# A change to a kernel

A Trainium2 kernel in raw Bass. Each change is traced through the code before it is run; then its result is given, and at the end why.

## The inputs

From the reference program:

~~~python
D_MODEL = 1024
BATCH = 1
SEQ = 1024
DEPTH = 1
CHUNK = 64
Q_BLOCK = 128
MEM_LEN = 256
EPS = 1e-6
MLA_HEADS = 4
MLA_Q_RANK = 256
MLA_KV_RANK = 128
MLA_NOPE = 64
MLA_ROPE = 32
MLA_V = 128
ROPE_THETA = 10000.0
FOX_HEADS = 4
FOX_DIM = 64
CHK_HEADS = 4
CHK_DIM = 64
CHK_LEFT = 8
BAND = (CHK_LEFT + 1) * CHUNK
REL_MAX = 128
REL_SIZE = (CHUNK - 1) + REL_MAX + 1
A_WIDTH = MLA_HEADS * MLA_V
B_WIDTH = FOX_HEADS * FOX_DIM
C_WIDTH = CHK_HEADS * CHK_DIM
MIX_WIDTH = A_WIDTH + B_WIDTH + C_WIDTH
IN_SIZES = (MLA_Q_RANK, MLA_KV_RANK, MLA_ROPE,
            B_WIDTH, B_WIDTH, B_WIDTH, FOX_HEADS,
            C_WIDTH, C_WIDTH, C_WIDTH)
IN_WIDTH = sum(IN_SIZES)
IN_SPLIT_POINTS = tuple(int(v) for v in np.cumsum(IN_SIZES)[:-1])
CROSS_HEADS = 4
CROSS_DIM = 128
CROSS_WIDTH = CROSS_HEADS * CROSS_DIM
FFN_HIDDEN = ((-(-(8 * D_MODEL) // 3) + 255) // 256) * 256
DEPTH_2 = 2
N_A = DEPTH_2 // 2
N_B = DEPTH_2 - N_A
EXPAND = 2
A_WIDTH_2 = EXPAND * D_MODEL
def setup_inputs(seed=0):
    out = dict(first_inputs(seed))
    for name, value in second_inputs(seed + 1).items():
        if name != "x":
            out[name + "_2"] = value
    return out
def setup_inputs(seed=0):
    import zlib
    import numpy as np
    out = dict(_drawn_inputs(seed))
    spreads = {}
    factors = {'norm_cross': 8.0,
     'norm_mem': 8.0,
     'norm_g_2': 4.283,
     'ada_b_2': 3.867,
     'a_scale_2': 3.146,
     'kv_norm_g_2': 8.0,
     'kv_ada_b_2': 8.0,
     'b_sinks_2': 50.548,
     'rel_bias_2': 3.385}
    for name, (base, spread) in spreads.items():
        noise = np.random.default_rng([zlib.crc32(name.encode()), seed]).standard_normal(out[name].shape)
        drawn = base * np.exp(spread * noise) if base else spread * noise
        out[name] = jnp.asarray(drawn.astype(out[name].dtype))
    for name, factor in factors.items():
        out[name] = (out[name] * factor).astype(out[name].dtype)
    return out
~~~

## The kernel

This version passes the check below. Parts that the changes do not touch are left out, as marked.

~~~python
from contextlib import ExitStack
import numpy as np
import concourse.bass as bass
from concourse import mybir
F32 = mybir.dt.float32
F32R = mybir.dt.float32r
BF16 = mybir.dt.bfloat16
ALU = mybir.AluOpType
ACT = mybir.ActivationFunctionType
AX = mybir.AxisListType
P = 128
D = 1024
T = 1024
NK = D // P
HALF = 512
QT = T // P
# ... lines 17 to 19 left out
HEADS = 4
NOPE, ROPE, MLA_DV = 64, 32, 128
HD = 64
FFN_TILES = 22
HID = 4
FFN_GROUPS = FFN_TILES // HID
FFN_REST = FFN_TILES - HID * FFN_GROUPS
POOL_GROUPS = 4
# ... lines 28 to 37 stand in the diff
S_V = 12
S_UKV = 24
S_UQ = S_UKV + 1
S_WO = S_UQ + 1
# ... lines 42 to 49 left out
S_BIN = S_KV + 2
S_BOUT = S_BIN + 16
BOUT_STRIPS = NK
N_STRIPS = S_BOUT + 2 * BOUT_STRIPS
# ... lines 54 to 61 left out
C_ID, C_ONE, C_CNT, C_EPS = 0, P, 2 * P, 2 * P + 64
# ... lines 63 to 65 left out
def build(nc, dram, out):
    ctx = ExitStack()
    with ctx:
        def sem(name):
            return ctx.enter_context(nc.semaphore(name))
        def sb(name, shape, dt=F32):
            return ctx.enter_context(nc.sbuf_tensor(name, shape, dt))
        def shared(tensors):
            with ExitStack() as phase:
                return [phase.enter_context(nc.sbuf_tensor(n, s, d)) for n, s, d in tensors]
# ... lines 76 to 87 left out
        shift_out = sb("shift_out", [P, 2])
        final_eps = sb("final_eps", [P, 8])
        raw = sb("raw", [P, 2, D])
        split_hi = sb("split_hi", [P, 2, 8, P], F32R)
        split_lo = sb("split_lo", [P, 2, 8, P], F32R)
        ident, ones = cf[:, C_ID:C_ID + P], cf[:, C_ONE:C_ONE + P]
# ... lines 94 to 96 left out
        sinks = sink_row[:, :]
        def col(name, i=0, n=1):
            return cols[:, COLS[name] + i:COLS[name] + i + n]
        mla_q, mla_k, mla_v, q_hi, q_lo = shared([
            ("mla_q", [P, HEADS, T], F32), ("mla_k", [P, HEADS, T], F32), ("mla_v", [P, QT, HALF], F32),
            ("q_hi", [P, 2, T], F32R), ("q_lo", [P, 2, T], F32R)])
# ... lines 103 to 109 stand in the diff
        (mem_k, mem_v, vbc, chk_bias, aug_q, aug_k, sq, sq_sum, rms, fox_q, fox_k, chk_q, chk_k) = shared([
            ("mem_k", [P, HEADS, MEM], F32), ("mem_v", [P, 2, HALF], F32), ("vbc", [P, QT, HALF], F32),
            ("chk_bias", [P, HEADS, CHK_SPAN], F32), ("aug_q", [P, T], BF16), ("aug_k", [P, T], BF16),
            ("sq", [P, T], F32), ("sq_sum", [P, T], F32), ("rms", [P, T], F32),
            ("fox_q", [P, 2, T], F32), ("fox_k", [P, 2, T], F32), ("chk_q", [P, 2, T], F32),
            ("chk_k", [P, 2, T], F32)])
        (_, _, _, _, _, _, _, _, mem_raw, mem_hi, mem_lo) = shared([
# ... lines 117 to 120 left out
        (_, _, cross_q, p2, pt2, osb2, sq2, sq_sum2, rms2) = shared([
# ... lines 122 to 124 left out
        (act_hi, act_lo, gated, ada_raw, ada_acc, rms3) = shared([
            ("act_hi", [P, HID, T], F32R), ("act_lo", [P, HID, T], F32R), ("gated", [P, 2, T], F32),
            ("ada_raw", [P, 3, 2 * D], F32), ("ada_acc", [P, 2 * D], F32), ("rms3", [P, T], F32)])
        (_, sq3, sq_sum3, sq4, sq_sum4, rms4, rms_end) = shared([
            ("w11", [P, 2 * HID + 2, T], F32), ("sq3", [P, T], F32), ("sq_sum3", [P, T], F32),
            ("sq4", [P, T], F32), ("sq_sum4", [P, T], F32), ("rms4", [P, T], F32),
            ("rms_end", [P, T], F32)])
        (p_hi, p_lo, y_hi, y_lo, sz, pool_a, pool_b) = shared([
# ... lines 133 to 140 stand in the diff
            ("out_sb", [P, NK, T], F32)])
        ps = ctx.enter_context(nc.psum_tensor("ps", [P, 8 * HALF], F32))
        def bank(b, n=HALF, at=0):
# ... lines 144 to 149 left out
        swa_vec_d = nc.dram_tensor("swa_vec_d", [SWA_HEADS, P, SWA_VEC], F32, kind="Internal").ap()
        x_spill_d = nc.dram_tensor("x_spill_d", [P, NK - KEPT, T], F32, kind="Internal").ap()
        raw_loaded = [sem(f"raw_loaded{r}") for r in range(2)]
        hi_split = sem("hi_split")
# ... lines 154 to 178 left out
            "cact_ready", "ada_summed", "ada_cols", "ada_read", "ada_ready"))
        ada_loaded = [sem(f"ada_loaded{r}") for r in range(3)]
        pool_pad, pool_u, pool_p, pool_phi, pool_plo, pool_sz = (sem(n) for n in (
# ... lines 182 to 189 stand in the diff
        shift_hi, shift_split, shift_done, shift_read, unscaled_read = (sem(n) for n in (
            "shift_hi", "shift_split", "shift_done", "shift_read", "unscaled_read"))
        out_scaled, out_dve, out_pool = sem("out_scaled"), sem("out_dve"), sem("out_pool")
        def need(eng, semaphore, value):
            if not isinstance(value, int) or value > 0:
                eng.wait_ge(semaphore, value)
        def strip_split(eng, s, i=0, per=0):
            eng.wait_ge(split_ready[s % 2], s // 2 + 1 + (per // 2) * i)
        def strip_through(eng, s, i=0, per=0):
            eng.wait_ge(strip_done[s % 2], s // 2 + 1 + (per // 2) * i)
        def rows(ap):
            return ap.bitcast(F32)
        def lane(name):
            return {s: sem(f"{name}_{s}") for s in ("squared", "added", "summed", "root", "rstd")}
# ... lines 204 to 222 left out
                act.wait_ge(n["sem"]["added"], n["added"] + k - 1)
            act.activation(n["sq"] if k else n["sq_sum"], n["src"](k), ACT.Square, scale=scale).then_inc(n["sem"]["squared"], 1)
        def norm_add(dve, n, k):
            dve.wait_ge(n["sem"]["squared"], n["squared"] + k + 1)
            if k >= 2:
                dve.wait_ge(n["sem"]["added"], n["added"] + k - 1)
            dve.tensor_tensor(n["sq_sum"], n["sq_sum"], n["sq"], ALU.add).then_inc(n["sem"]["added"], 1)
# ... lines 230 to 233 left out
                pe.wait_ge(n["sem"]["added"], n["added"] + n["nk"] - 1)
            else:
                pe.wait_ge(n["sem"]["squared"], n["squared"] + 1)
# ... lines 237 to 242 left out
            mm.then_inc(n["sem"]["summed"], 1)
        def norm_root(act, n, floor=None):
            act.wait_ge(n["sem"]["summed"], n["done"] + 1)
            out, src = (n["rms"], n["stat"]) if n["columns"] is None else (norm_cols(n), n["columns"])
            act.activation(out, src, ACT.Sqrt, bias=eps if floor is None else floor, scale=1.0 / (n["nk"] * P))\
               .then_inc(n["sem"]["root"], 1)
        def norm_inverse(dve, n):
            dve.wait_ge(n["sem"]["root"], n["done"] + 1)
            out = n["rms"] if n["columns"] is None else norm_cols(n)
            dve.reciprocal(out, out).then_inc(n["sem"]["rstd"], 1)
        def norm_diagonal(dve, n):
# ... lines 254 to 256 left out
            dve.tensor_tensor(diag, ident.unsqueeze(1).to_broadcast([P, tiles, P]),
                              norm_cols(n).unsqueeze(2).to_broadcast([P, tiles, P]), ALU.mult).then_inc(n["sem"]["rstd"], 1)
        def norm_spread(pe, n):
            pe.wait_ge(n["sem"]["rstd"], n["inverse"] + 2)
# ... lines 261 to 266 left out
        def norm_rows_ready(eng, n):
            eng.wait_ge(norm_rows, n["spread"] + 1)
        def norm_rstd_ready(eng, n):
            eng.wait_ge(n["sem"]["rstd"], n["inverse"] + 1)
        def split_plan(order, src, hi, lo, gain, shift=None, norm=None, tmp=None):
# ... lines 272 to 288 left out
        def split_scale(dve, p, k):
            i = p["at"][k]
            dve.wait_ge(norm_lo, p["split"] + i - 1)
            dve.scalar_tensor_tensor(out=p["tmp"][:, i % 2, :], in0=p["src"](k), scalar=p["gain"](k), in1=p["norm"]["rms"],
                                     op0=ALU.mult, op1=ALU.mult).then_inc(norm_scaled, 1)
        def split_low(dve, p, k):
            i = p["at"][k]
            dve.wait_ge(norm_hi, p["split"] + i + 1)
            hi = rows(p["hi"](k))
            if p["norm"]:
                dve.scalar_tensor_tensor(out=p["lo"](k), in0=p["tmp"][:, i % 2, :], scalar=p["shift"](k), in1=hi,
                                         op0=ALU.add, op1=ALU.subtract).then_inc(norm_lo, 1)
            else:
                dve.scalar_tensor_tensor(out=p["lo"](k), in0=p["src"](k), scalar=p["gain"](k), in1=hi,
                                         op0=ALU.mult, op1=ALU.subtract).then_inc(norm_lo, 1)
# ... lines 304 to 310 left out
        def split_there(eng, p, k=None):
            eng.wait_ge(norm_lo, p["split"] + (len(p["order"]) if k is None else p["at"][k] + 1))
# ... lines 313 to 342 left out
        def product(pe, acc, slot, pieces, width=T, before=None, free=None, start=True, stop=True):
            spans = [(a, min(a + HALF, width)) for a in range(0, width, HALF)]
            for j, (w, hi, lo) in enumerate(pieces):
                if before:
                    before(j)
                first, last = start and j == 0, stop and j == len(pieces) - 1
# ... lines 349 to 380 left out
        def reached(eng, a, what, n):
            if n > 0:
                eng.wait_ge(a[what], a["base"][what] + n)
# ... lines 384 to 425 left out
        def batch_copied(eng, a, b):
            kind, n, _ = a["batches"][b]
# ... lines 428 to 491 left out
        def attention_dve(dve, a, link):
            units, per = a["units"], a["per"]
            def maximum(u):
# ... lines 495 to 502 left out
                dve.tensor_tensor_reduce(unit_probs(a, u), s, unit["bias"], 1.0, -3.0e38,
                                         ALU.add, ALU.max, rowmax[:, u:u + 1]).then_inc(a["biased"], 1)
            def floor(u):
                unit = units[u]
                if unit["bias"] is not None:
                    a["n_biased"] += 1
                    reached(dve, a, "biased", a["n_biased"])
                    dve.tensor_scalar(negmax[:, u:u + 1], rowmax[:, u:u + 1], -3.0e38 if unit["sink"] is None else unit["sink"],
                                      -1.0, ALU.max, ALU.mult).then_inc(a["max_ready"], 1)
# ... lines 512 to 517 left out
            def sink(g):
# ... lines 519 to 521 left out
                dve.tensor_tensor(rinv[:, u0:u1], sinks[:, s0:s0 + per], negmax[:, u0:u1], ALU.add).then_inc(a["sink_arg"], 1)
# ... lines 523 to 541 left out
            def finish_group(g):
# ... lines 543 to 546 left out
                if f["gate"] is None:
                    reached(dve, a, "o_hi", g + 1)
                    dve.tensor_tensor(f["lo"](g), turned, rows(f["hi"](g)), ALU.subtract).then_inc(a["o_mid"], 1)
# ... lines 550 to 553 left out
            def split_gated(g):
                f = a["finish"]
                reached(dve, a, "o_hi", g + 1)
                dve.tensor_tensor(f["lo"](g), gtmp[:, :].rearrange("p (f q) -> p f q", q=P), rows(f["hi"](g)),
                                  ALU.subtract).then_inc(a["o_lo"], 1)
# ... lines 559 to 580 left out
        def attention_act(act, a):
            units, per = a["units"], a["per"]
            def exponential(u):
# ... lines 584 to 588 left out
                act.activation(p, unit_scores(a, u) if unit["bias"] is None else p, ACT.Exp,
                               bias=negmax[:, u:u + 1], accum_out=rowsum[:, u:u + 1]).then_inc(a["exp_done"], 1)
# ... lines 591 to 600 left out
            def finish_group(g):
# ... lines 602 to 608 left out
                act.copy(f["hi"](g), src).then_inc(a["o_hi"], 1)
# ... lines 610 to 622 left out
        def unit(scores, n, values, bias=None, sink=None, sink_index=None):
            return dict(scores=scores, n=n, values=values, dv=values[0].shape[-1], bias=bias, sink=sink, sink_index=sink_index)
        mix_units = []
        for t in range(QT):
            q_tok = slice(t * P, (t + 1) * P)
            for h in range(HEADS):
                n = (t + 1) * P
                sc = [[(mla_q[0:96, h, q_tok], mla_k[0:96, h, lo:hi], lo, hi)] for lo, hi in key_banks(n)]
                sc[-1].append((ident_bf, chunk_mask, t * P, n))
                mix_units.append(unit(sc, n, [mla_v[:, kb, h * P:(h + 1) * P] for kb in range(t + 1)]))
        for t in range(QT):
            q_tok = slice(t * P, (t + 1) * P)
            for h in range(HEADS):
# ... lines 636 to 638 left out
                sc = [[(fox_q[r, h // 2, q_tok], fox_k[r, h // 2, lo:hi], lo, hi),
# ... lines 640 to 642 left out
        for t in range(QT):
            q_tok = slice(t * P, (t + 1) * P)
            first = max(0, t - 4)
            for h in range(HEADS):
                r = slice(HD * (h % 2), HD * (h % 2) + HD)
                n = (t + 1 - first) * P
                sc = [[(chk_q[r, h // 2, q_tok], chk_k[r, h // 2, first * P + lo:first * P + hi], lo, hi)]
                      for lo, hi in key_banks(n)]
                mix_units.append(unit(sc, n, [vbc[:, kb, 256 + h * HD:256 + (h + 1) * HD] for kb in range(first, t + 1)],
                                      bias=chk_bias[:, h, CHK_SPAN - n:CHK_SPAN]))
        cross_units = []
        for t in range(QT):
            for h in range(HEADS):
                cross_units.append(unit([[(cross_q[:, h, t * P:(t + 1) * P], mem_k[:, h, :], 0, MEM)]], MEM,
                                        [mem_v[:, kb, h * P:(h + 1) * P] for kb in range(2)]))
        swa_units, swa_order = [], list(range(1, QT)) + [0]
# ... lines 659 to 670 stand in the diff
        att_mix["dst"] = lambda g: ytok[:, g % QT, mix_columns[g // QT][0]:mix_columns[g // QT][1]]
        def mixed_square(act, g):
            a, b = mix_columns[g // QT]
# ... lines 674 to 677 left out
        def mixed_root(act, p0, p1):
            a, b = mix_columns[p0]
            act.wait_ge(y_sq, QT * p1)
            act.activation(ystat[:, 1, QT * p0:QT * p1], ystat[:, 0, QT * p0:QT * p1], ACT.Sqrt, bias=eps,
# ... lines 682 to 686 left out
        def mixed_scale(dve, part, t):
            a, b = mix_columns[part]
            g = QT * part + t
            dve.tensor_scalar(ytok[:, t, a:b], ytok[:, t, a:b], ystat[:, 2, g:g + 1], None, ALU.mult).then_inc(y_scaled, 1)
# ... lines 691 to 700 left out
        att_cross = attention_plan(cross_units, HEADS, 3, p2, pt2, dict(
            osb=lambda g: osb2[:, g % 2, :], depth=2, gate=None,
            hi=lambda g: h_hi[:, 0:4, g * P:(g + 1) * P], lo=lambda g: h_lo[:, 0:4, g * P:(g + 1) * P]))
# ... lines 704 to 712 left out
        at = 2 * CHK_VEC + SWA_VEC
# ... lines 714 to 717 left out
        swa_tab = vflat[0:33, at + 2 * HEADS:at + 2 * HEADS + SWA_HEADS]
# ... lines 719 to 721 left out
        def _(sp):
# ... lines 723 to 745 left out
            sp.dma_start(sinks, dram["sinks"].to_broadcast([P, SWA_HEADS])).then_inc(late_in, 16)
# ... lines 747 to 751 left out
            sp.dma_start(swa_tab, dram["swa_tab"]).then_inc(onehot_in, 16)
# ... lines 753 to 767 left out
            with sp.Fori(1, 4) as i:
                ffn_group(i)
            with sp.Fori((S_FFN_FULL + 4 * FFN_STRIPS) // 2, (S_BOUT + BOUT_STRIPS) // 2) as i:
                for r in range(2):
                    load_strip(r, i, 2)
            with sp.Fori((S_BOUT + BOUT_STRIPS) // 2, N_STRIPS // 2) as i:
                for r in range(2):
                    load_strip(r, i, 2, BOUT_STRIPS)
            for part, tok in enumerate(out_tokens):
                for k in range(NK):
                    if part and k in POOL_OUT:
                        sp.wait_ge(out_pool, POOL_OUT.index(k) + 1)
                    else:
                        sp.wait_ge(out_dve, NK * part + k + 1)
                    sp.dma_start(out[:, k, tok], out_sb[:, k, tok]).then_inc(out_done, 16)
# ... lines 783 to 788 stand in the diff
                hi = split_hi[:, r, :, :].rearrange("p a n -> p (a n)")
                lo = split_lo[:, r, :, :].rearrange("p a n -> p (a n)")
                pool.tensor_tensor(hi, raw[:, r, :], ones[:, 0:1].to_broadcast([P, D]), ALU.mult).then_inc(hi_split, 1)
                pool.wait_ge(hi_split, 2 * i + r + 1)
                pool.tensor_tensor(lo, raw[:, r, :], rows(hi), ALU.subtract).then_inc(split_ready[r], 1)
# ... lines 794 to 800 stand in the diff
            pool.wait_ge(out_scaled, 2 * NK)
            for k in POOL_OUT:
                at = out_sb[:, k, out_tokens[1]]
                pool.tensor_tensor(at, at, rms5[:, out_tokens[1]], ALU.mult).then_inc(out_pool, 1)
        @block.tensor
        def _(pe):
# ... lines 807 to 857 left out
            pe.matmul(bank(7, SWA_VEC)[0:SWA_HEADS, :], swa_tab, swa_one, start=True, stop=True).then_inc(vec_summed, 1)
# ... lines 859 to 908 left out
            def mix_ready(eng, u):
                if u == 0:
                    eng.wait_ge(ukv_act, 5)
                    eng.wait_ge(ukv_dve, 5)
                    eng.wait_ge(kr_copied, 4)
                    eng.wait_ge(uq_act, 3)
                    eng.wait_ge(uq_dve, 7)
                if u == QT * HEADS:
                    eng.wait_ge(aug_done, 16 * 6)
                if u == 2 * QT * HEADS:
                    eng.wait_ge(chk_ready, 2)
# ... lines 920 to 950 left out
            def cross_ready(eng, u):
                if u == 0:
                    eng.wait_ge(cq_evac, 4)
# ... lines 954 to 963 left out
            def ffn_group(i, hid, first, ada):
                s0, per = (S_FFN, 0) if first else (S_FFN_FULL, FFN_STRIPS)
                g0, o0 = (0, 0) if first else (FFN_REST + HID * i, 8 + 8 * i)
                for j in range(hid):
# ... lines 968 to 972 left out
                    product(pe, pair(0), 0, h_pieces(cross_order) if first and j == 0 else all_h,
                            before=as_split(pe, sp_ffn) if first and j == 0 else None).then_inc(strip_done[0], 1)
# ... lines 975 to 985 left out
                        pe.wait_ge(n_ffn["sem"]["root"], n_ffn["done"] + 1)
# ... lines 987 to 1034 left out
                            pe.wait_ge(n_pool["sem"]["root"], 1)
# ... lines 1036 to 1056 left out
                            pe.wait_ge(n_end1["sem"]["root"], n_end1["done"] + 1)
# ... lines 1058 to 1107 left out
            for j in range(16):
# ... lines 1109 to 1114 left out
                elif j == 3:
                    pe.wait_ge(kv_v, 1)
                elif 4 <= j < 12:
                    pe.wait_ge(bin_z, j - 3)
                elif j >= 12:
                    pe.wait_ge(bin_q, j - 11)
                product(pe, pair(j % 4), s % 2, all_h, before=None if j else as_split(pe, sp_q)).then_inc(strip_done[s % 2], 1)
                if j == 1:
                    pe.wait_ge(kv_vt, 1)
                    for t in range(QT):
                        mm = pe.transpose(bank(6 + t // 4, P, (t % 4) * P), swa_q[:, NK - 1, t * P:(t + 1) * P], ident)
                    mm.then_inc(kv_turned, 1)
# ... lines 1127 to 1135 stand in the diff
            def out_product(part, j, ks=range(NK)):
                tok, i = out_tokens[part], NK * part + j
                s = S_BOUT + i
                if ks[0] == 0:
                    strip_split(pe, s)
                    need(pe, bout_res, i - 3)
                mm = product(pe, bank((first_bank + i) % 4), s % 2, [(k, h_hi[:, k, tok], h_lo[:, k, tok]) for k in ks], HALF,
# ... lines 1143 to 1165 left out
        def _(act):
# ... lines 1167 to 1187 left out
            act.activation(mem_raw[:, 0, :], bank(6, MEM), ACT.Sqrt, bias=eps, scale=1.0 / D).then_inc(mem_rstd, 1)
# ... lines 1189 to 1201 left out
            act.wait_ge(n_mix["sem"]["squared"], n_mix["squared"] + NK)
# ... lines 1203 to 1212 left out
            act.copy(swa_vec, bank(7, SWA_VEC)[0:SWA_HEADS, :]).then_inc(vec_copied, 1)
            act.wait_ge(vec_copied, 3)
            act.dma_start(chk_vec_d, chk_vec.unsqueeze(1).to_broadcast([HEADS, P, CHK_VEC])).then_inc(vec_out, 16)
            act.dma_start(swa_vec_d, swa_vec.unsqueeze(1).to_broadcast([SWA_HEADS, P, SWA_VEC])).then_inc(vec_out, 16)
# ... lines 1217 to 1220 left out
            act.wait_ge(n_cq["sem"]["added"], n_cq["added"] + 1)
# ... lines 1222 to 1233 left out
            act.activation(mraw[0:HEADS, 5, :], mraw[0:HEADS, 5, :], ACT.Ln, bias=ones[0:HEADS, 0:1]).then_inc(fox_log, 1)
# ... lines 1235 to 1238 left out
            part = [mraw[0:HEADS, 5, :].bitcast(BF16)[:, 0:T], mraw[0:HEADS, 5, :].bitcast(BF16)[:, T:2 * T],
                    mraw[0:HEADS, 4, :].bitcast(BF16)[:, 0:T]]
            for r in range(3):
                act.dma_start(aug_q[r:P:32, :], part[r]).then_inc(aug_done, 16)
                act.dma_start(aug_k[r + 3:P:32, :], part[r]).then_inc(aug_done, 16)
# ... lines 1244 to 1265 left out
            for f in range(NK):
                if f == 2:
                    mixed_root(act, 1, 3)
                for c in range(2):
                    j = 2 * f + c
                    act.wait_ge(y_turned, j + 1)
                    act.activation(h_hi[:, f, c * HALF:(c + 1) * HALF], bank(2 + j % 4), ACT.Copy, scale=col("outn", f)).then_inc(y_hi_done, 1)
# ... lines 1273 to 1332 left out
            for e in range(2):
                act.wait_ge(unscaled_read, e + 1)
                act.wait_ge(shift_read, e + 1)
                act.activation(sz[:, e, :], sz[:, e, :], ACT.Silu, bias=shift_out[:, e:e + 1]).then_inc(pool_sz, 1)
# ... lines 1337 to 1371 left out
            act.dma_start(x_spill_d, xT[:, KEPT:, :]).then_inc(x_spilled, 16)
            act.wait_ge(shift_read, 4)
            for e in (2, 3):
                act.wait_ge(unscaled_read, e + 1)
# ... lines 1376 to 1383 stand in the diff
            act.dma_start(swa_bias[:, :, :], bass.AP(swa_vec_d.tensor, P - 1, [[SWA_VEC - 1, P], [P * SWA_VEC, SWA_HEADS], [1, 2 * P]]))\
               .then_inc(swa_in, 16)
            for j in range(8):
                strip_through(act, S_BIN + j)
# ... lines 1388 to 1393 stand in the diff
            attention_act(act, att_swa)
            reached(act, att_swa, "o_lo", 2 * QT)
            def residual_again(part):
                tok = out_tokens[part]
                act.dma_start(xT[:, KEPT:, tok], x_spill_d[:, :, tok]).then_inc(x_again[part], 16)
            residual_again(0)
            for part, tok in enumerate(out_tokens):
                for k in range(NK):
                    act.wait_ge(bout_res, NK * part + k + 1)
                    norm_square(act, n_fin[part], k)
                    act.activation(out_sb[:, k, tok], xT[:, k, tok], ACT.Copy, scale=col("final2", k)).then_inc(out_scaled, 1)
                    if not part and k == NK // 2:
                        residual_again(1)
                    if part and k == 0:
                        norm_root(act, n_fin[0])
                    if part and k == 1:
# ... lines 1410 to 1413 left out
        def _(dve):
# ... lines 1415 to 1420 left out
            dve.tensor_tensor(final_eps[:, :], col("final", 0, 8), col("final", 0, 8), ALU.mult).then_inc(final_sq, 1)
            dve.wait_ge(final_sq, 1)
            dve.tensor_scalar(final_eps[:, :], final_eps[:, :], EPS, None, ALU.add).then_inc(final_sq, 1)
# ... lines 1424 to 1426 left out
            dve.tensor_tensor(sq[:, :], sq[:, :], sq_sum[:, :], ALU.add).then_inc(mem_sq, 1)
# ... lines 1428 to 1441 left out
            for k in range(4, NK):
                norm_add(dve, n_mix, k)
                if k in (5, 6):
                    j = k - 5
                    strip_through(dve, MEMK_STRIPS[2 * j + 1])
                    dve.tensor_tensor(mem_k[:, 2 * j:2 * j + 2, :], bank(4 + j).rearrange("p (h m) -> p h m", m=MEM),
                                      mem_raw[:, 0, :].unsqueeze(1).to_broadcast([P, 2, MEM]), ALU.mult).then_inc(memk_evac, 1)
            norm_inverse(dve, n_mix)
            norm_rstd_ready(dve, n_mix)
            for j in range(3):
                strip_through(dve, FEAT_STRIPS[j])
                dve.tensor_tensor(mraw[:, j, :], feature_pair(j), rms[:, :], ALU.mult).then_inc(feat_evac, 1)
# ... lines 1454 to 1457 left out
            dve.tensor_tensor(mraw[:, 3, :], feature_pair(3), rms[:, :], ALU.mult).then_inc(feat_evac, 1)
# ... lines 1459 to 1461 left out
            dve.scalar_tensor_tensor(out=zb, in0=za, scalar=-1.0, in1=za, op0=ALU.mult, op1=ALU.min).then_inc(fox_neg, 1)
            link(dve.tensor_tensor(mraw[32:64, 3, :], mraw[64:96, 3, :], mraw[64:96, 5, :], ALU.mult))
            link(dve.tensor_tensor(mraw[32:64, 4, :], mraw[96:128, 3, :], mraw[96:128, 5, :], ALU.mult))
            dve.tensor_tensor(mraw[32:64, 5, :], mraw[32:64, 3, :], mraw[32:64, 4, :], ALU.add).then_inc(rope_done, 1)
# ... lines 1466 to 1468 left out
            for t in range(1, QT, 2):
                dve.tensor_scalar(vbc[:, t, :], bank(t), tok_rstd[:, 2 + t:3 + t], None, ALU.mult).then_inc(v_evac[1], 1)
# ... lines 1471 to 1482 left out
            def latents():
                for k, n, gain in ((2, n_ckv, col("kvn")), (0, n_cq, col("qn", 0)), (1, n_cq, col("qn", 1))):
                    norm_rstd_ready(dve, n)
                    dve.scalar_tensor_tensor(out=mraw[:, k, :], in0=mraw[:, k, :], scalar=gain, in1=n["rms"],
                                             op0=ALU.mult, op1=ALU.mult).then_inc(latent_scaled, 1)
# ... lines 1488 to 1493 left out
            for j in range(8):
                dstf, factor = ((fox_q, HD ** -0.5), (fox_k, 1.0), (chk_q, HD ** -0.5), (chk_k, 1.0))[j // 2]
                strip_through(dve, FEAT_STRIPS[4 + j])
                dve.scalar_tensor_tensor(out=dstf[:, j % 2, :], in0=feature_pair(4 + j), scalar=factor, in1=rms[:, :],
                                         op0=ALU.mult, op1=ALU.mult).then_inc(feat_evac, 1)
# ... lines 1499 to 1522 left out
            for j in range(2):
                dve.wait_ge(uq_tile, j + 1)
                dve.tensor_tensor(mraw[:, 2 + j, :], feature_pair(j), mraw[:, j, :], ALU.mult).then_inc(uq_dve, 1)
            dve.wait_ge(uq_dve, 2)
            for h in range(HEADS):
                r = slice(ROPE * h, ROPE * h + ROPE)
                dve.tensor_tensor(mla_q[NOPE:NOPE + ROPE, h, :], mraw[r, 2, :], mraw[r, 3, :], ALU.add).then_inc(uq_dve, 1)
            strip_through(dve, S_UQ)
            dve.tensor_scalar(mla_q[0:NOPE, 3, :], feature_pair(3)[NOPE:P, :], (NOPE + ROPE) ** -0.5, None, ALU.mult).then_inc(uq_dve, 1)
# ... lines 1532 to 1545 left out
            for j in range(NK):
                strip_through(dve, S_WO + j)
                dve.wait_ge(x_in[j // 2], 32)
                dve.tensor_tensor(xT[:, j, :], xT[:, j, :], pair(j % 2), ALU.add).then_inc(wo_res, 1)
# ... lines 1550 to 1558 left out
            for j in range(4):
                strip_through(dve, S_CQ + j)
                dve.scalar_tensor_tensor(out=cross_q[:, j, :], in0=pair(j % 2), scalar=P ** -0.5, in1=rms2[:, :],
                                         op0=ALU.mult, op1=ALU.mult).then_inc(cq_evac, 1)
            attention_dve(dve, att_cross, link)
            for o in range(8):
# ... lines 1565 to 1568 left out
                dve.tensor_tensor(xT[:, o, :], xT[:, o, :], pair(o % 2), ALU.add).then_inc(co_res, 1)
# ... lines 1570 to 1581 left out
            def ada_add(i, k):
                r = k % 3
                dve.wait_ge(ada_loaded[r], 16 * ((3, 3, 2)[r] * i + k // 3 + 1))
                if k == 0:
                    dve.tensor_scalar(ada_acc[:, :], ada_raw[:, r, :], cact[:, 0:1], None, ALU.mult).then_inc(ada_summed, 1)
                else:
                    dve.wait_ge(ada_summed, 8 * i + k)
                    dve.scalar_tensor_tensor(out=ada_acc[:, :], in0=ada_raw[:, r, :], scalar=cact[:, k:k + 1],
                                             in1=ada_acc[:, :], op0=ALU.mult, op1=ALU.add).then_inc(ada_summed, 1)
            def ffn_group(i, hid, first, ada, end=False):
                s0, per = (S_FFN, 0) if first else (S_FFN_FULL, FFN_STRIPS)
                g0, o0, f0 = (0, 0, 0) if first else (FFN_REST + HID * i, 8 + 8 * i, 6 + 4 * i)
                for j in range(hid):
                    strip_through(dve, s0 + 2 * j, i, per)
                    need(dve, ffn_lo, g0 + j - 1)
                    dve.tensor_tensor(gated[:, j % 2, :], pair(0), rms3[:, :], ALU.mult).then_inc(ffn_gate, 1)
                    strip_through(dve, s0 + 2 * j + 1, i, per)
                    dve.wait_ge(ffn_silu, g0 + j + 1)
                    dve.tensor_tensor(gated[:, j % 2, :], gated[:, j % 2, :], pair(1), ALU.mult).then_inc(ffn_mul, 1)
                    dve.wait_ge(ffn_mul, g0 + j + 1)
                    dve.tensor_tensor(gated[:, j % 2, :], gated[:, j % 2, :], rms3[:, :], ALU.mult).then_inc(ffn_done, 1)
# ... lines 1603 to 1608 left out
                for o in range(8):
# ... lines 1610 to 1615 left out
                    dve.tensor_tensor(xT[:, o, :], xT[:, o, :], pair(2 + o % 2), ALU.add).then_inc(ffn_res, 1)
# ... lines 1617 to 1641 left out
            dve.tensor_tensor(gmod[:, 0, :], gmod[:, 0, :], col("final", 0, 8), ALU.mult).then_inc(ada_ready, 1)
# ... lines 1643 to 1649 left out
            def unscaled(src, dst, rms, shift):
                e = shift[0]
                dve.tensor_tensor(dst, src, rms, ALU.mult).then_inc(unscaled_read, 1)
                dve.tensor_reduce(shift_out[:, e:e + 1], shift[1], AX.X, ALU.add).then_inc(shift_read, 1)
# ... lines 1654 to 1663 left out
            for g, window in enumerate(POOL_WINDOWS):
                s0 = S_POOL + POOL_STRIPS * g
                for j in range(4):
# ... lines 1667 to 1673 left out
                    dve.scalar_tensor_tensor(out=dst[:, 16:], in0=src[:, 16:], scalar=1.0 / window, in1=pair(j % 2),
                                             op0=ALU.mult, op1=ALU.subtract).then_inc(pool_p, 1)
                    dve.wait_ge(pool_phi, 4 * g + j + 1)
                    dve.tensor_tensor(p_lo[:, j, :], dst[:, 16:], rows(p_hi[:, j, :]), ALU.subtract).then_inc(pool_plo, 1)
                if g == 0:
                    norm_inverse(dve, n_end1)
                    norm_rstd_ready(dve, n_end1)
                    for k in range(NK):
                        dve.scalar_tensor_tensor(out=xT[:, k, :], in0=xT[:, k, :], scalar=col("final", k), in1=rms_end[:, :],
                                                 op0=ALU.mult, op1=ALU.mult).then_inc(end1_done, 1)
                    dve.wait_ge(end1_done, NK)
                for half in range(2):
                    for e in range(2):
# ... lines 1687 to 1694 left out
                        dve.scalar_tensor_tensor(out=(pool_a, pool_b)[e][:, 16:], in0=pair(e), scalar=col("ascale", 4 * g + t),
                                                 in1=sz[:, e, :], op0=ALU.mult, op1=ALU.mult).then_inc(pool_g, 1)
# ... lines 1697 to 1701 left out
                for o in range(8):
# ... lines 1703 to 1707 left out
                    dve.scalar_tensor_tensor(out=xT[:, o, :], in0=pair(o % 2), scalar=adav[:, 16 + o:17 + o],
                                             in1=xT[:, o, :], op0=ALU.mult, op1=ALU.add).then_inc(pool_res, 1)
# ... lines 1710 to 1719 left out
            def key_tile(i):
                if i == 1:
                    strip_through(dve, S_KV)
                    unscaled(pair(2), swa_q[:, NK - 2, :], rms5[:, :], (0, bank(1, 2)))
# ... lines 1724 to 1729 stand in the diff
            dve.wait_ge(late_in, 16 * 2)
            attention_dve(dve, att_swa, link)
            def out_scale(part, k):
                at = out_sb[:, k, out_tokens[part]]
                dve.tensor_tensor(at, at, rms5[:, out_tokens[part]], ALU.mult).then_inc(out_dve, 1)
            for part, tok in enumerate(out_tokens):
                for j in range(NK):
                    i = NK * part + j
                    if j == KEPT:
                        dve.wait_ge(x_again[part], 16)
                    strip_through(dve, S_BOUT + i)
                    dve.scalar_tensor_tensor(out=xT[:, j, tok], in0=bank((att_swa["slot"][len(swa_units) - 4] + i) % 4),
                                             scalar=adav[:, 40 + j:41 + j],
                                             in1=xT[:, j, tok], op0=ALU.mult, op1=ALU.add).then_inc(bout_res, 1)
                    for k in late_tiles(j):
                        norm_add(dve, n_fin[part], k)
# ... lines 1746 to 1761 left out
def _strip_tiles(w, tiles, k0, nk):
    parts = [w[(k0 + k) * P:(k0 + k + 1) * P, t * P:(t + 1) * P] for t in tiles for k in range(nk)]
    parts += [np.zeros((P, P), w.dtype)] * (8 - len(parts))
    return np.stack(parts, 1).reshape(P, 8 * P)
def _strip_rows(w, k0):
    return np.concatenate([w[k0 * P:(k0 + 1) * P], w[(k0 + 1) * P:(k0 + 2) * P]], 1)
def _strips(v):
# ... lines 1769 to 1774 left out
    at = np.cumsum((0,) + sizes)
# ... lines 1776 to 1781 left out
    first = dict(zip(MEMK_STRIPS + FEAT_STRIPS + MEMV_STRIPS + list(range(S_V, S_V + 4)), memk + feats + memv + values))
# ... lines 1783 to 1791 left out
    out += [_strip_tiles(v["w_cq"][0], [t], 0, 8) for t in range(4)]
    out += [_strip_tiles(v["w_co"][0], [2 * t, 2 * t + 1], 0, 4) for t in range(4)]
    gu, down = v["w_gu"][0], v["w_down"][0]
    for k0 in [0] + list(range(FFN_REST, FFN_TILES, HID)):
        hid = HID if k0 else FFN_REST
        for t in range(k0, k0 + hid):
            out += [_strip_tiles(gu, [t], 0, 8), _strip_tiles(gu, [FFN_TILES + t], 0, 8)]
        n = 8 // hid
        out += [_strip_tiles(down, range(n * o, n * o + n), k0, hid) for o in range(hid)]
    a_in, a_out = v["a_w_in_2"][0], v["a_w_out_2"][0]
    for g in range(POOL_GROUPS):
        wg = v["a_w_group_2"][0, g]
        u = [_strip_tiles(a_in, [4 * g + j], 0, 8) for j in range(4)]
        z = [_strip_tiles(a_in, [16 + 4 * g + j], 0, 8) for j in range(4)]
        gg = [_strip_tiles(wg, [2 * j, 2 * j + 1], 0, 4) for j in range(2)]
# ... lines 1807 to 1814 stand in the diff
    return np.asarray(a).reshape(-1, P).T
def _constants():
    cf = np.zeros((P, N_CF), np.float32)
# ... lines 1818 to 1826 left out
    cb = np.concatenate(masks, 1).astype(mybir.dt.np(BF16))
    pos = np.arange(T, dtype=np.float32)
    inv = np.float32(10000.0) ** (-np.arange(0, ROPE, 2, dtype=np.float32) / np.float32(ROPE))
# ... lines 1830 to 1850 left out
def kernel(**inputs):
# ... lines 1852 to 1854 left out
    vectors = [v["norm_mix"][0], v["q_norm"][0], v["kv_norm"][0], v["out_norm"][0], v["norm_cross"][0],
               v["norm_mem"][0], v["norm_ffn"][0], v["final_norm"], v["final_g_2"], v["norm_g_2"][0], v["norm_g_2"][1],
               v["kv_norm_g_2"], v["ada_b_2"][0], v["ada_b_2"][1], v["kv_ada_b_2"], v["a_scale_2"][0], v["c_2"][0],
               np.concatenate([v["f_bias"][0], np.zeros(P - HEADS, np.float32)])]
    arrays = dict(_constants())
    arrays["cols"] = np.ascontiguousarray(np.concatenate([_columns(a) for a in vectors], 1))
    arrays["strips"] = _strips(v)
    ada = np.concatenate([v["ada_w_2"][0], v["ada_w_2"][1], v["kv_ada_w_2"]], 1)
# ... lines 1863 to 1871 stand in the diff
        dram[name] = nc.dram_tensor("in_" + name, a.shape, mybir.dt.from_np(a.dtype), kind="ExternalInput").ap()
        feed["in_" + name] = a
    out = nc.dram_tensor("out_T", [P, NK, T], F32, kind="ExternalOutput").ap()
    build(nc, dram, out)
    r = run_bass_kernel_spmd(nc, [feed], core_ids=[0])
    got = r.results[0]["out_T"]
    return np.ascontiguousarray(np.asarray(got).transpose(1, 0, 2).reshape(D, T).T)[None]
~~~

## The check

Each version is built for the chip and then run in the instruction-level simulator with its race detector on. The run must end, and the outputs must be finite and agree with the reference within bounds. A version can fail by a data race, a semaphore race, a deadlock, NaN or inf, wrong values, a read of memory that it has not written, or a refusal by the build. The simulator fills memory that was never written with NaN and refuses most reads of bytes that still belong to an earlier tile.

## Change 1, to the kernel above

~~~diff
--- before.py
+++ after.py
@@ -28,10 +28,11 @@
 CHUNK = 64
 CHK_SPAN = 640
 SWA_HEADS = 16
+SWA_HEAD_ORDER = [e * SWA_HEADS // 2 + j for j in range(SWA_HEADS // 2) for e in range(2)]
 SWA_VEC = 3 * P - 1
 CHK_VEC = CHK_SPAN + P - 1
 REL_SIZE = 192
-KEPT = 2
+KEPT = 1
 MEMK_STRIPS = [0, 1, 3, 4]
 FEAT_STRIPS = [2, 5, 10, 11] + list(range(16, 24))
 MEMV_STRIPS = [6, 7, 8, 9]
@@ -103,7 +104,8 @@
         _, p1, pt1 = shared([("mla_qkv", [P, 3 * HEADS, T], F32), ("p1", [P, 4, HALF], F32), ("pt1", [P, 4, HALF], F32)])
         h_hi, h_lo = sb("h_hi", [P, NK, T], F32R), sb("h_lo", [P, NK, T], F32R)
         mraw, kv_hi, kv_lo = shared([("mraw", [P, 6, T], F32), ("kv_hi", [P, T], F32R), ("kv_lo", [P, T], F32R)])
-        _, swa_bias, p3, pt3 = shared([("x_kept", [P, KEPT, T], F32), ("swa_bias", [P, SWA_HEADS, 2 * P], F32), ("p3", [P, 4, 2 * P], F32),
+        _, swa_klo, swa_bias, p3, pt3 = shared([("x_kept", [P, KEPT, T], F32), ("swa_klo", [P, T], F32R),
+                                                ("swa_bias", [P, SWA_HEADS, 2 * P], F32), ("p3", [P, 4, 2 * P], F32),
                                     ("pt3", [P, 4, 2 * P], F32)])
         xT = sb("xT", [P, NK, T])
         ytok = xT
@@ -133,8 +135,9 @@
             ("p_hi", [P, 4, T], F32R), ("p_lo", [P, 4, T], F32R), ("y_hi", [P, 4, T], F32R),
             ("y_lo", [P, 4, T], F32R), ("sz", [P, 2, T], F32), ("pool_a", [P, T + 16], F32),
             ("pool_b", [P, T + 16], F32)])
-        (swa_q, swa_z, swa_k, swa_v, osb3, gtmp) = shared([
-            ("swa_q", [P, NK, T], F32), ("swa_z", [P, NK, T], F32), ("swa_k", [P, 2, T], F32),
+        (swa_q, swa_z, swa_khi, swa_k, swa_v, osb3, gtmp) = shared([
+            ("swa_q", [P, NK, T], F32), ("swa_z", [P, NK, T], F32), ("swa_khi", [P, 2, T], F32R),
+            ("swa_k", [P, 2 * P], F32),
             ("swa_v", [P, QT, P], F32), ("osb3", [P, HALF], F32), ("gtmp", [P, HALF], F32)])
         (sq5, sq_sum5, rms5, tmp5, out_sb) = shared([
             ("sq5", [P, T], F32), ("sq_sum5", [P, T], F32), ("rms5", [P, T], F32), ("tmp5", [P, 2, T], F32),
@@ -182,8 +185,8 @@
             "pool_pad", "pool_u", "pool_p", "pool_phi", "pool_plo", "pool_sz"))
         pool_tile, pool_g, pool_yhi, pool_ylo, pool_res = (sem(n) for n in (
             "pool_tile", "pool_g", "pool_yhi", "pool_ylo", "pool_res"))
-        kv_k, kv_vt, kv_turned, kv_v, bin_q, bin_z = (sem(n) for n in (
-            "kv_k", "kv_vt", "kv_turned", "kv_v", "bin_q", "bin_z"))
+        kv_k, kv_klo, kv_vt, kv_turned, kv_v, bin_q, bin_z, q_split = (sem(n) for n in (
+            "kv_k", "kv_klo", "kv_vt", "kv_turned", "kv_v", "bin_q", "bin_z", "q_split"))
         x_spilled, swa_in, bout_res, out_done = (sem(n) for n in ("x_spilled", "swa_in", "bout_res", "out_done"))
         x_again = [sem(f"x_again{part}") for part in range(2)]
         y_inv, final_sq, final_root, end1_done = (sem(n) for n in ("y_inv", "final_sq", "final_root", "end1_done"))
@@ -659,12 +662,17 @@
         for t in swa_order:
             first = max(0, t - 1)
             n = (t + 1 - first) * P
+            q_tok, k_tok = slice(t * P, (t + 1) * P), slice(first * P, (t + 1) * P)
             for h in range(SWA_HEADS):
-                r = slice(HD * (h % 2), HD * (h % 2) + HD)
-                kv = h // 8
+                kv = h % 2
+                r = slice(HD * kv, HD * kv + HD)
+                stack = (h_hi, h_lo)[kv]
+                if t < 2:
+                    sc = [(swa_q[r, h // 2, q_tok], swa_k[r, k_tok], 0, n)]
+                else:
+                    sc = [(stack[:, h // 2, q_tok], swa_khi[:, kv, k_tok], 0, n), (stack[r, h // 2, q_tok], swa_klo[r, k_tok], 0, n)]
                 swa_units.append(unit(
-                    [[(swa_q[r, h // 2, t * P:(t + 1) * P], swa_k[r, kv, first * P:(t + 1) * P], 0, n)]], n,
-                    [swa_v[:, kb, kv * HD:(kv + 1) * HD] for kb in range(first, t + 1)],
+                    [sc], n, [swa_v[:, kb, kv * HD:(kv + 1) * HD] for kb in range(first, t + 1)],
                     bias=swa_bias[:, h, 2 * P - n:2 * P], sink=sinks[:, h:h + 1], sink_index=h // 8 * 8))
         mix_columns = ((0, 512), (512, 768), (768, 1024))
         att_mix = attention_plan(mix_units, HEADS, 2, p1, pt1, None)
@@ -783,6 +791,7 @@
             sp.wait_ge(out_done, 16 * 2 * NK)
         @block.gpsimd
         def _(pool):
+            q_splits = [0]
             def split(r, i=0):
                 pool.wait_ge(raw_loaded[r], 16 * i + 16)
                 need(pool, strip_done[r], i)
@@ -794,7 +803,26 @@
             pool.wait_ge(consts_in, 16 * 2)
             for r in range(2):
                 split(r)
-            with pool.Fori(1, N_STRIPS // 2) as i:
+            with pool.Fori(1, S_BOUT // 2) as i:
+                for r in range(2):
+                    split(r, i)
+            pool.wait_ge(bin_q, 8)
+            for t in swa_order[1:-1]:
+                for g in range(2):
+                    for kv in range(2):
+                        part = slice(4 * g, 4 * g + 4), slice(t * P, (t + 1) * P)
+                        r, other = slice(HD * kv, HD * kv + HD), slice(HD * (1 - kv), HD * (1 - kv) + HD)
+                        stack = (h_hi, h_lo)[kv]
+                        hi = stack[(r,) + part]
+                        if q_splits[0]:
+                            pool.wait_ge(q_split, q_splits[0])
+                        pool.tensor_tensor(hi, swa_q[(r,) + part], ones[r, 0:1].unsqueeze(2).to_broadcast([HD, 4, P]), ALU.mult)\
+                            .then_inc(q_split, 1)
+                        q_splits[0] += 2
+                        pool.wait_ge(q_split, q_splits[0] - 1)
+                        pool.tensor_tensor(stack[(other,) + part], swa_q[(r,) + part], rows(hi), ALU.subtract).then_inc(q_split, 1)
+            pool.wait_ge(q_split, q_splits[0])
+            with pool.Fori(S_BOUT // 2, N_STRIPS // 2) as i:
                 for r in range(2):
                     split(r, i)
             norm_rows_ready(pool, n_fin[1])
@@ -1127,9 +1155,13 @@
             def swa_ready(eng, u):
                 if u == 2:
                     eng.wait_ge(bin_q, 8)
+                t, h = u // SWA_HEADS, u % SWA_HEADS
+                if 0 < t < QT - 1 and h % 8 == 0:
+                    eng.wait_ge(q_split, 8 * (t - 1) + 4 * (h // 8 + 1))
+                    eng.wait_ge(kv_klo, 2)
                 if u == 0:
                     eng.wait_ge(bin_q, 6)
-                    eng.wait_ge(kv_k, 4)
+                    eng.wait_ge(kv_k, 5)
                     eng.wait_ge(kv_v, 1)
             n_units = len(att_swa["units"])
             first_bank = att_swa["slot"][n_units - 4]
@@ -1376,8 +1408,9 @@
                 if e == 2:
                     for kv in range(2):
                         for r in range(2):
-                            act.activation(swa_k[HD * r:HD * r + HD, kv, :], swa_q[HD * kv:HD * kv + HD, NK - 2, :], ACT.Identity,
+                            act.activation(swa_khi[HD * r:HD * r + HD, kv, :], swa_q[HD * kv:HD * kv + HD, NK - 2, :], ACT.Identity,
                                            bias=shift_out[HD * kv:HD * kv + HD, 0:1]).then_inc(kv_k, 1)
+                    act.activation(swa_k[:, :], swa_q[:, NK - 2, 0:2 * P], ACT.Identity, bias=shift_out[:, 0:1]).then_inc(kv_k, 1)
                 else:
                     act.activation(swa_q[:, NK - 1, :], swa_q[:, NK - 1, :], ACT.Identity, bias=shift_out[:, 1:2]).then_inc(kv_vt, 1)
             act.wait_ge(x_spilled, 16)
@@ -1388,6 +1421,8 @@
                 act.activation(swa_z[:, j, :], pair(j % 4), ACT.Silu).then_inc(bin_z, 1)
             for j in range(8):
                 strip_through(act, S_BIN + 8 + j)
+                if j == NK - 2:
+                    act.wait_ge(kv_klo, 2)
                 act.mul(swa_q[:, j, :], pair(j % 4), HD ** -0.5).then_inc(bin_q, 1)
                 if j == 0:
                     act.activation(cact[:, :], cact[:, :], ACT.Exp)
@@ -1724,6 +1759,12 @@
             split_scaled(dve, sp_q, key_tile)
             strip_through(dve, S_KV + 1)
             unscaled(pair(3), swa_q[:, NK - 1, :], rms5[:, :], (1, bank(2, 2)))
+            dve.wait_ge(kv_k, 4)
+            dve.wait_ge(x_spilled, 16)
+            for kv in range(2):
+                r = slice(HD * kv, HD * kv + HD)
+                dve.scalar_tensor_tensor(out=swa_klo[r, :], in0=swa_q[r, NK - 2, :], scalar=shift_out[r, 0:1],
+                                         in1=rows(swa_khi[r, kv, :]), op0=ALU.add, op1=ALU.subtract).then_inc(kv_klo, 1)
             dve.wait_ge(kv_turned, 1)
             dve.tensor_copy(swa_v[:, :, :].rearrange("p t n -> p (t n)"), pair(3)).then_inc(kv_v, 1)
             dve.wait_ge(swa_in, 16)
@@ -1807,8 +1848,10 @@
         out += u + z[0:2] + gg[0:1] + z[2:4] + gg[1:2] if g else z[0:2] + u + z[2:4] + gg
         out += [_strip_tiles(a_out, [2 * o, 2 * o + 1], 4 * g, 4) for o in range(4)]
     out += [_strip_tiles(v["w_kv_2"], [t], 0, 8) for t in range(2)]
-    out += [_strip_tiles(v["b_w_in_2"][0], [t], 0, 8) for t in list(range(8, 16)) + list(range(8))]
-    out += [_strip_tiles(v["b_w_out_2"][0], [t], 0, 8) for t in range(8)]
+    b_in = v["b_w_in_2"][0].reshape(D, 2, SWA_HEADS, HD)[:, :, SWA_HEAD_ORDER].reshape(D, 2 * D)
+    b_out = v["b_w_out_2"][0].reshape(SWA_HEADS, HD, D)[SWA_HEAD_ORDER].reshape(D, D)
+    out += [_strip_tiles(b_in, [t], 0, 8) for t in list(range(8, 16)) + list(range(8))]
+    out += [_strip_tiles(b_out, [t], 0, 8) for t in range(8)]
     assert len(out) == N_STRIPS - BOUT_STRIPS
     return np.stack(out)
 def _columns(a):
@@ -1863,9 +1906,9 @@
     arrays["ada"] = np.ascontiguousarray(ada.reshape(NK, P, 4, 2 * D).transpose(2, 0, 1, 3).reshape(32, P, 2 * D))
     arrays["xT"] = np.ascontiguousarray(v["x"][0].T.reshape(NK, P, T).transpose(1, 0, 2))
     arrays["memT"] = np.ascontiguousarray(v["mem"][0].T.reshape(NK, P, MEM).transpose(1, 0, 2))
-    arrays["sinks"] = np.ascontiguousarray(v["b_sinks_2"])
+    arrays["sinks"] = np.ascontiguousarray(v["b_sinks_2"][:, SWA_HEAD_ORDER])
     arrays["chk_tab"] = np.ascontiguousarray(v["rel_bias"][0].T)
-    arrays["swa_tab"] = np.concatenate([v["rel_bias_2"], np.ones((1, SWA_HEADS), np.float32)], 0)
+    arrays["swa_tab"] = np.concatenate([v["rel_bias_2"][:, SWA_HEAD_ORDER], np.ones((1, SWA_HEADS), np.float32)], 0)
     nc = bacc.Bacc("TRN2", target_bir_lowering=False, num_devices=1)
     dram, feed = {}, {}
     for name, a in arrays.items():
~~~

### Trace

1. Hunks in order.
- Constants: `SWA_HEAD_ORDER` = [0, 8, 1, 9, …]; `KEPT` 2 → 1, which sizes `x_spill_d`, `x_kept` and the reload.
- Group over `xT`: `swa_klo` [P, T] F32R stands between `x_kept` and `swa_bias`.
- SWA group: `swa_khi` [P, 2, T] F32R and `swa_k` [P, 256] F32 replace `swa_k` [P, 2, T].
- New semaphores `kv_klo` and `q_split`.
- `swa_units`: `kv = h % 2`; for t ≥ 2 two F32R matmuls from `h_hi`/`h_lo`, `swa_khi` and `swa_klo`.
- GpSimd: the strip loop is cut at `S_BOUT // 2`; between the parts, q is split into `h_hi`/`h_lo`.
- `swa_ready`: waits on `q_split`, `kv_klo`, and `kv_k` 5.
- ScalarE: writes `swa_khi` and `swa_k`; waits on `kv_klo` 2 before tile 6 of `swa_q`.
- VectorE: writes `swa_klo`.
- Host: head order applied to `b_in`, `b_out`, `sinks`, `swa_tab`.

2. Space. The group over `xT` holds 4096 + 4096 + 16384 + 4096 + 4096 = 32768 bytes, as before (8192 + 16384 + 8192) and equal to `xT`. The SWA group grows by the 1024 bytes of `swa_k`. The whole total cannot be formed, since several groups are left out.

3. Is `swa_klo` written while its bytes are still `xT` tile 1? With `KEPT` = 1 the spill `xT[:, KEPT:, :]` covers tile 1, and VectorE has `dve.wait_ge(x_spilled, 16)` before the write. Among the other readers of `xT` tile 1 is `split_scaled(dve, sp_q, key_tile)`, earlier on VectorE; the ScalarE side of that split is left out. The reload `residual_again(0)` follows `reached(act, att_swa, "o_lo", 2 * QT)`, after all scores, and `if j == KEPT: dve.wait_ge(x_again[part], 16)` follows the constant. The printed lines order these accesses.

4. `kv_k` now reaches 5: four `swa_khi` writes, then `swa_k`. VectorE waits for 4 and reads `swa_khi[r, kv, :]`; TensorE waits for 5 at u = 0. All increments come from ScalarE. The `scalar_tensor_tensor` has `in0`, `scalar` and `in1` all on rows `r`, so the start partitions agree, which is what the Trainium skill's "VectorE: DVE Perf Modes" requires. `shift_out[:, 0:1]` is read after the `kv_k` wait, and ScalarE waited on `shift_read` 4 before those increments. `swa_q[:, 6, :]` is overwritten by `act.mul` at j = 6 only after `act.wait_ge(kv_klo, 2)`; `kv_klo` follows `kv_k` 4. The fifth activation also reads `swa_q[:, 6, 0:256]`, and ScalarE itself waits on no value 5. But `kv_klo` 2 does not imply it, and whether the many semaphore-gated instructions between order this same-engine write-after-read is not traced here; a weak suspicion.

5. Can the cut loop deadlock? GpSimd splits strips up to `S_BOUT - 1`, then waits `bin_q` 8, which needs strips up to `S_BIN + 15 = S_BOUT - 1`. The pair count needs `S_BOUT` even: the sync engine's loop ends `(S_BOUT + BOUT_STRIPS) // 2` suggest that, and `N_STRIPS = S_BOUT + 16`. Strips `S_BOUT` onward are first needed in `out_product`. No cycle here.

6. Are `h_hi`/`h_lo` free at the split? Their last readers are the 16 `product(..., all_h)` calls. `bin_q` 8 follows `strip_through(act, S_BIN + 15)`, the last product, and matmuls complete in program order. The wait closes that hazard.

7. `q_split` counts. `swa_order` = [1, …, 7, 0], so `swa_order[1:-1]` = 2..7. Each t gives 2 × 2 × 2 = 8 increments, 48 in all. In `swa_ready`, `u // SWA_HEADS` is the position: position 1 is token tile 2. First trip u = 16 waits 4 (t = 2, g = 0, both kv); u = 24 waits 8; u = 64 (tile 5) waits 28; u = 104 (tile 7, h = 8) waits 8·5 + 8 = 48. The condition `0 < t < QT - 1` covers positions 1..6; position 7 is tile 0 and uses `swa_q`. Heads 0..7 read tiles `h // 2` = 0..3, which is g = 0. On GpSimd each instruction waits for the one before: 1, then 2, 3, up to 48. The counts agree.

8. Does the attention's finish write `h_hi`/`h_lo` over the split q? `out_product` reads `h_hi[:, k, tok]`, so the finish writes there; the plan `att_swa` is left out. There are `2 * QT` groups of 8 heads, each 512 features, which is four tiles at one token tile, as in `att_cross`. Group g (position p, half) would then write tiles 4·half..4·half+3 at token tile `swa_order[p]`, exactly the part its own score matmuls read. Those matmuls precede exp, the value product and the finish, through semaphores, and GpSimd's write precedes them through `q_split`. Tiles 1 and 0 are not touched by GpSimd. With `swa_order` mapping in the passing plan, the overlap is ordered.

9. Values. For kv = 0, `h_hi` rows 0..63 hold q hi and rows 64..127 hold q lo; `swa_khi[:, 0]` holds k hi on both halves. The first matmul gives (hi + lo)·khi. The second, `stack[r]` against `swa_klo[r]`, gives hi·klo. For kv = 1, `h_lo` rows 64..127 hold hi, rows 0..63 lo; the same result. For t < 2, `swa_k[r, k_tok]` spans 0..256 (t = 1) and 0..128 (t = 0), within 256 columns, and rows `r` hold kv head `h % 2`. Position h = 2j + e is original head 8e + j, whose kv head is e. `b_in` permutes both halves, `b_out` its rows, `sinks` and `swa_tab` their columns; `sink_index = h // 8 * 8` counts positions. The layout is consistent.

10. PSUM. Both matmuls of a unit write columns 0..n of one bank: the first with 128 rows, the second with 64 rows at row 0 or 64. The Trainium skill's "PSUM — Partial Sum Buffer" names a collision for different row tiles of one tiling mode in one bank. Within a unit the two tiling modes differ, and consecutive units alternate slots. How the score emitter sets `start` is left out; `mix_units` already pass lists of several pieces, with FOX pieces over the same span.

11. Legality of the GpSimd subtract. `pool.tensor_tensor(stack[(other,) + part], swa_q[(r,) + part], rows(hi), ALU.subtract)` reads both inputs on rows `r` and writes rows `other`, 64 partitions away. The inputs agree in start partition. The Trainium skill's "GPSIMD Engine Reference" states that core k serves partitions 16k..16k+15 for ordinary compute, which raises doubt about a shifted output on this engine. It states no build rule refusing it. This is the largest open risk. The F32R matmul operands are all written under F32R names: `h_hi`, `h_lo`, `swa_khi`, `swa_klo`. The multiply's broadcast `ones[r, 0:1].unsqueeze(2)` gives [64, 1, 1] → [64, 4, 128], matching the shape.

12. Same-name hazards. GpSimd reads `swa_q` after `bin_q` 8, and no printed line writes `swa_q` later. `swa_khi` and the shifted `swa_v`, `osb3`, `gtmp` lie past the group of `sq5` … `out_sb`; `swa_khi` lies at bytes 65536..73728 as `swa_k` did, while `out_sb` ends at 53248. The earlier pool group ends at 65536 + 8192 + 8320 = 82048, so `swa_k` at 73728..74752 takes bytes of `pool_a`, which `swa_v` held before; the pool phase ends before the residual that feeds these projections.

13. Weighing. No printed line gives a fault certain on every schedule. The possible faults, in order met: a build refusal of the partition-shifted GpSimd output or for space (step 11, step 2), then a same-engine race on `swa_q` tile 6 (step 4). The riskiest new access is GpSimd's write into `h_hi`/`h_lo`, closed in front by `pool.wait_ge(bin_q, 8)` and behind by `eng.wait_ge(q_split, 8 * (t - 1) + 4 * (h // 8 + 1))`. The version is expected to pass.

Verdict before the run: it passes the check (chance of passing: 62 in 100).

### Result

The version passed the check.

## Why change 1 passed

A near version failed with a data race:

~~~text
RaceCondition: Serialization hazard (Pool instruction with Q7 core 0 reading SBUF partitions 64-79 then Pool instruction with Q7 core 4 reading SBUF partitions 64-79): the earlier instruction is Pool instruction #417 and engine Pool is only synchronized with Pool instructions through #416 when the current instruction issues; two Q7 cores both reading, or both writing, the same 16 SBUF partitions at the same time can corrupt data and hang the Pool engine (seen on trn2 hardware). Make the Pool engine wait for the earlier instruction's completion before it issues the current one.
Earlier instruction:
[cut]
~~~

From that version to this one:

~~~diff
--- before.py
+++ after.py
@@ -815,4 +815,6 @@
                         stack = (h_hi, h_lo)[kv]
                         hi = stack[(r,) + part]
+                        if q_splits[0]:
+                            pool.wait_ge(q_split, q_splits[0])
                         pool.tensor_tensor(hi, swa_q[(r,) + part], ones[r, 0:1].unsqueeze(2).to_broadcast([HD, 4, P]), ALU.mult)\
                             .then_inc(q_split, 1)
@@ -820,4 +822,5 @@
                         pool.wait_ge(q_split, q_splits[0] - 1)
                         pool.tensor_tensor(stack[(other,) + part], swa_q[(r,) + part], rows(hi), ALU.subtract).then_inc(q_split, 1)
+            pool.wait_ge(q_split, q_splits[0])
             with pool.Fori(S_BOUT // 2, N_STRIPS // 2) as i:
                 for r in range(2):
~~~

The weakest place was the new GpSimd loop that splits `swa_q` into `h_hi`/`h_lo`. The subtract writes `stack[(other,) + part]` from inputs on rows `r`, so its output lies 64 partitions from its inputs, while the multiply keeps all operands on `r`. Q7 cores are counted from the start partition of the operand, so neighbouring instructions can put different cores on the same 16 partitions.

The rule comes from the message: two Q7 cores both reading, or both writing, the same 16 SBUF partitions at once can corrupt data and hang the engine, so the later instruction must wait for the earlier one's completion.

In the near version only the subtract waited, on its own multiply. The message names #417, core 0 reading partitions 64-79, then core 4 reading them, synchronized only through #416. The message is cut before it prints the instructions, but the printed code fits one pair. Core 0 reads partitions 64-79 in an instruction whose inputs start at row 64, and core 4 reads them only in an instruction that starts at row 0 and spans more than 64 partitions. That is the last subtract (kv = 1, inputs on rows 64..127) followed by the 128-partition multiply of `split`. A multiply inside the loop does not fit: it spans 64 rows and reads the other half from the subtract before it.

This version adds two waits, and the second closes that pair. `if q_splits[0]: pool.wait_ge(q_split, q_splits[0])` holds each multiply until the previous subtract completes (2, 4, …, 46). The final `pool.wait_ge(q_split, q_splits[0])`, value 48, holds the strip loop. The chip was not run.

The trace in hindsight. One premise is shown false. Step 11 applied the fixed map of core k to partitions 16k..16k+15 to the new instructions, but the message shows core 0 reading partitions 64-79. Step 13 left the hazard between Q7 cores out of its list of possible faults.

Step 7 decided it: "each instruction waits for the one before: 1, then 2, 3, up to 48" is the chain that the near version lacked. The counts hold: 6 × 8 = 48, with waits 4, 8, 28 and 48. The step treated the chain as counting only and did not name the hazard between Q7 cores.

The pass settles, for the build and the simulator, the shifted GpSimd output (step 11), the space (step 2) and `swa_q` tile 6 (step 4). It settles nothing about the chip. Steps 3, 8 and 10 rested on left-out lines, and step 5 guessed that `S_BOUT` is even.

To carry over. This includes the first older instruction that follows the new block.
